# A change to a kernel

A Trainium2 kernel in raw Bass for eight cores. Each change is traced through the code before it is run; then its result is given, and at the end why.

## The inputs

From the reference program:

~~~python
D_MODEL = 1024
BATCH = 1
SEQ = 16384
DEPTH = 1
DEC_BATCH = 8
DEC_SEQ = 32
PAST_LEN = 4096
CHUNK = 64
MIX_WIDTH = D_MODEL
CONV_WIDTH = MIX_WIDTH // 2
CONV_HEADS = 8
CONV_K = 3
CONV_HIST = CONV_K - 1
POOL_WIDTH = MIX_WIDTH - CONV_WIDTH
POOL_WINDOWS = (2, 4, 8, 16)
POOL_GROUPS = len(POOL_WINDOWS)
POOL_GROUP = POOL_WIDTH // POOL_GROUPS
POOL_HIST = max(POOL_WINDOWS) - 1
IN_COLS = 3 * CONV_WIDTH + POOL_WIDTH
D_FF = 4 * D_MODEL
PLE_DIM = 256
EPS = 1e-6
kernel_name = "hybrid_conv_pool_streaming_encoder_step"
def setup_inputs(seed: int = 0) -> dict:
    key = jax.random.key(seed)
    ks = jax.random.split(key, 24)
    f32 = jnp.float32
    nrm = lambda k, s, sc: jax.random.normal(k, s, f32) * sc
    gain = lambda k, s: 1.0 + 0.05 * jax.random.normal(k, s, f32)
    return {
        "x_prompt": nrm(ks[0], (BATCH, SEQ, D_MODEL), 1.0),
        "x_sample": nrm(ks[1], (DEC_BATCH, DEC_SEQ, D_MODEL), 1.0),
        "state_conv": nrm(ks[2], (DEPTH, DEC_BATCH, CONV_HIST, CONV_WIDTH), 1.0),
        "state_pool": nrm(ks[3], (DEPTH, DEC_BATCH, POOL_HIST, POOL_WIDTH), 1.0),
        "p_prompt": nrm(ks[4], (DEPTH, BATCH, SEQ, PLE_DIM), 1.0),
        "p_sample": nrm(ks[5], (DEPTH, DEC_BATCH, DEC_SEQ, PLE_DIM), 1.0),
        "g_mix": gain(ks[6], (DEPTH, D_MODEL)),
        "w_in": nrm(ks[7], (DEPTH, D_MODEL, IN_COLS), D_MODEL ** -0.5),
        "w_conv": nrm(ks[8], (DEPTH, CONV_K, CONV_WIDTH), CONV_K ** -0.5),
        "w_pool": nrm(ks[9], (DEPTH, POOL_GROUPS, POOL_GROUP, POOL_GROUP), POOL_GROUP ** -0.5),
        "pool_scale": gain(ks[10], (DEPTH, POOL_WIDTH)),
        "w_out": nrm(ks[11], (DEPTH, MIX_WIDTH, D_MODEL), MIX_WIDTH ** -0.5),
        "g_mlp": gain(ks[12], (DEPTH, D_MODEL)),
        "w_up": nrm(ks[13], (DEPTH, D_MODEL, D_FF), D_MODEL ** -0.5),
        "w_down": nrm(ks[14], (DEPTH, D_FF, D_MODEL), D_FF ** -0.5),
        "g_ple": gain(ks[15], (DEPTH, D_MODEL)),
        "w_ple": nrm(ks[16], (DEPTH, PLE_DIM, D_MODEL), PLE_DIM ** -0.5),
        "w_ple_gate": nrm(ks[17], (DEPTH, D_MODEL, D_MODEL), D_MODEL ** -0.5),
        "g_final": gain(ks[18], (D_MODEL,)),
    }
~~~

## The kernel

This version passes the check below. Parts that the changes do not touch are left out, as marked.

~~~python
import contextlib
import numpy as np
import concourse.bass as bass
import concourse.mybir as mybir
from concourse.bass_utils import run_bass_kernel_spmd
F32 = mybir.dt.float32
BF16 = mybir.dt.bfloat16
AF = mybir.ActivationFunctionType
ALU = mybir.AluOpType
NCORES = 8
D = 1024
KD = 8
NPT = 2048
NSAMP = 32
NTOK = NPT + NSAMP
NHALO = 16
NT = 5
TS = (416, 416, 416, 416, 416)
OFF = tuple(sum(TS[:t]) for t in range(NT + 1))
assert OFF[NT] == NTOK
TW0 = TS[0] + NHALO
TM = max(TS)
L = NT - 1
LASTP = TS[L] - NSAMP
DFF = 4096
NB = 8
FB = DFF // NB
NI4 = D // 256
EPS = 1e-6
WINDOWS = (2, 4, 8, 16)
ARENA_BYTES = 212736
ZORDER = [("u", 0), ("u", 1), ("u", 2), ("u", 3), ("v", 0), ("v", 1), ("c", 0), ("c", 1), ("b", 0), ("b", 1),
          ("v", 2), ("v", 3), ("c", 2), ("c", 3), ("b", 2), ("b", 3)]
ZBASE = {"b": 0, "c": 512, "v": 1024, "u": 1536}
CHUNK_COLS = tuple(ZBASE[kind] + 128 * c for kind, c in ZORDER[::2])
NCST = 16 + 64 + 68 + 32
TREE_ON_POOL = (
# ... lines 38 to 43 left out
TREE_S_ON_POOL = {(0, 0), (2, 0), (2, 1), (2, 2), (3, 0), (3, 1), (3, 2), (3, 3)}
MS = (352, 352, 344, 344, 344, 344)
NM = len(MS)
MO = tuple(sum(MS[:m]) for m in range(NM + 1))
MM = max(MS)
PAIRS = NM // 2
assert MO[NM] == NTOK
NORMS = ((0, 0), (1, 0), (2, 0), (3, 0), (4, 0), (0, 1), (1, 1), (2, 1), (3, 1), (4, 1), (5, 1),
         (0, 2), (1, 2), (0, 3), (1, 3), (2, 2), (3, 2), (2, 3), (4, 2), (5, 2), (3, 3), (4, 3))
NI = {tg: m for m, tg in enumerate(NORMS)}
SECOND = {(5, 2), (4, 3)}
BEFORE = {m: max(i for i in range(m) if (NORMS[i] in SECOND) == (tg in SECOND)) if tg not in ((0, 0), (5, 2)) else 0 for tg, m in NI.items()}
GATES_IN = ((), (0, 1), (2,))
GATES_AT = 14
LM = NM - 1
UPS = [(p, c, h) for p in range(PAIRS) for ss in ([(0, 1), *((q,) for q in range(2, 8))] if p == 0 else [(q,) for q in range(8)])
       for h in range(2) for q in ss for c in range(4 * q, 4 * q + 4)]
UI = {u: i for i, u in enumerate(UPS)}
UPP = len(UPS) // PAIRS
M1, M2, M6, M5, M7, M3, M4 = range(7)
DORD = [(i, j) for i in range(D // 256) for j in range(7)]
DORD.remove((1, M1))
DORD.insert(2, (1, M1))
DI = {ij: n for n, ij in enumerate(DORD)}
XDONE = 28 * PAIRS
class Seen:
    def __init__(self, h):
        self.h, self.top = h, {}
    def wait_ge(self, sem, n):
        if self.top.get(sem, 0) < n:
            self.top[sem] = n
            self.h.wait_ge(sem, n)
class Bump:
    def __init__(self, base, limit):
        self.p = base
        self.limit = limit
    def take(self, nbytes):
        nbytes = (nbytes + 31) // 32 * 32
        o = self.p
        self.p += nbytes
        assert self.p <= self.limit, ("SBUF arena overflow", self.p, self.limit)
        return o
class Ctx:
    pass
def build_program():
    nc = bass.Bass("TRN2", target_bir_lowering=False)
    stack = contextlib.ExitStack()
    def din(name, shape):
        return nc.dram_tensor(name, list(shape), F32, kind="ExternalInput").ap()
    def dout(name, shape):
        return nc.dram_tensor(name, list(shape), F32, kind="ExternalOutput").ap()
    def sem(name):
        return stack.enter_context(nc.semaphore(name))
# ... lines 97 to 105 left out
    arena = stack.enter_context(nc.sbuf_tensor("arena", [128, ARENA_BYTES // 4], F32))
    PS = [stack.enter_context(nc.psum_tensor("ps%d" % i, [128, 512], F32)) for i in range(8)]
    ACCB = 6
    def vf32(off, n):
        return arena[:, off // 4: off // 4 + n]
    def vbf(off, n):
        return arena[:, off // 4: off // 4 + n // 2].bitcast(BF16)
    per = Bump(0, ARENA_BYTES)
    W = [TW0] + list(TS[1:])
    X = vf32(per.take(KD * (NHALO + NTOK) * 4), KD * (NHALO + NTOK)).rearrange("p (k n) -> p k n", k=KD)
# ... lines 116 to 122 left out
    RT = [vf32(per.take(TW0 * 4), TW0) for _ in range(4)]
    RM = [vf32(per.take(MM * 4), MM) for _ in range(4)]
# ... lines 125 to 127 left out
    RING = [vbf(win_o + 8192 * q, 4096) for q in range(4)]
    BT = 2 * 16 * MM
    T_o = per.take(6656 + 2 * KD * TW0)
    HA_o = (T_o + 6656, T_o)
    HZ = [vbf(HA_o[i], KD * W[i]).rearrange("p (k n) -> p k n", k=KD) for i in range(2)]
    SQ_o = per.take(KD * TM * 4)
    TMP = [vf32(per.take(MM * 4), MM) for _ in range(6)]
    assert per.p >= T_o + 3 * BT
    U_o = per.p
    def hm(m):
        return vbf(T_o + m % 2 * 2 * KD * MM, KD * MS[m]).rearrange("p (k n) -> p k n", k=KD)
    r = Bump(U_o, ARENA_BYTES)
    mix1_o = r.take(2 * KD * TM)
    CP, CS = Ctx(), Ctx()
    def piece(k, size, dt=4):
        o = r.take(k * size * dt)
        return (vf32(o, k * size) if dt == 4 else vbf(o, k * size)).rearrange("p (k n) -> p k n", k=k)
# ... lines 145 to 154 left out
    MIX = [vbf(o, KD * TM).rearrange("p (k n) -> p k n", k=KD) for o in (mix0_o, mix1_o)]
# ... lines 156 to 159 left out
    NS = [vbf(N_o + 4096 * i, 2048).rearrange("p (k n) -> p k n", k=16) for i in range(2)]
    wple = vbf(q.take(4096), 2048).rearrange("p (k n) -> p k n", k=2)
    PT = [vbf(q.take(4 * MM), 2 * MM).rearrange("p (k n) -> p k n", k=2) for _ in range(2)]
    R3 = [vf32(q.take(MM * 4), MM) for _ in range(2)]
    FH = [F_o[key] + 16 * MM for key in ((0, 0), (1, 0), (0, 1), (1, 1))]
    WG = [[vbf(o, 2048).rearrange("p (c k n) -> p c k n", c=2, k=KD) for o in os_] for os_ in (FH, [win_o + 4096 * i for i in range(4)])]
    TMG = [vf32(o + 4096, MM) for o in FH]
    def units(off, p):
        return vbf(off, 16 * MS[2 * p]).rearrange("p (k n) -> p k n", k=16)
    def FB_(p, par, half):
        return units(F_o[par, half], p)
    def TB(p, j):
        return FB_(p, 0, 1) if j == 3 else units(T_o + BT * {2: 0, 1: 1, 4: 2}[j], p)
    g = Bump(U_o, U_o + 4 * BT)
    HG = [vbf(o, KD * MM).rearrange("p (k n) -> p k n", k=KD) for o in (N_o, SQ_o, N_o, T_o, T_o + 2 * KD * MM, N_o)]
    SQA = vf32(SQ_o, KD * TM)
    SQ = SQA[:, 0:7 * TW0].rearrange("p (k n) -> p k n", k=7)
    SQB = vf32(g.take(KD * TM * 4), KD * TM)
    PT.append(vbf(g.take(4 * MM), 2 * MM).rearrange("p (k n) -> p k n", k=2))
    TMG_LAST = [vf32(g.take(MM * 4), MM) for _ in range(6)]
    def xt_(t, full=False):
        return X[:, :, 0 if full and t == 0 else NHALO + OFF[t]:NHALO + OFF[t] + TS[t]]
    def xs(t, k, full=False):
        return xt_(t, full)[:, k, :]
    def xm(m, k):
        return X[:, k, NHALO + MO[m]:NHALO + MO[m] + MS[m]]
    def xm4(m, half):
        return X[:, 4 * half:4 * half + 4, NHALO + MO[m]:NHALO + MO[m] + MS[m]]
    def width(t, g):
        return MS[t] if g else W[t]
    def tmg(m, d):
        b = TMG if m <= GATES_IN[2][-1] else TMG_LAST
        return b[(8 * m + d) % len(b)][:, 0:MS[m]], len(b)
    def scale_at(t, g):
        if g == 0:
            return RT[2 * (t % 2)]
        if g == 1:
            return RM[t % 4]
        if g == 2:
            return RT[t % 4]
        return R3[t % 2]
    def hg(m):
        return HG[m][:, :, 0:MS[m]]
    def sq_at(t, g):
        return SQB if (t, g) in SECOND else SQA
# ... lines 205 to 214 left out
    z_mm = {kind: sem("z_mm_" + kind) for kind in "uvcb"}
    pm_mm, o_mm, n_mm, u_mm, d_mm, g_mm = (sem(s + "_mm") for s in ("pm", "o", "n", "u", "d", "g"))
    sq0, sq0v, sq0a = sem("sq0"), sem("sq0v"), sem("sq0a")
    sq, nadd, nsum = sem("sq"), [sem("nadd0"), sem("nadd1")], sem("nsum")
# ... lines 219 to 235 left out
    BANK = {}
    def nth(p, i, j):
        return 28 * p + DI[i, j] + 1
    def tree_at(c, k):
        return c * (c + 1) // 2 + k
    def taken(kind, t, c):
        return [(z_ev[kind], 4 * t + c + 1)] + ([(z_ev_s[kind], c + 1)] if t == L else [])
    def tensor(h):
        pe = Seen(h)
        busy, kept, rot = [[] for _ in range(8)], {ACCB, ACCB + 1}, [0]
        def bank(name, evicted):
            while rot[0] % 8 in kept:
                rot[0] += 1
            b = rot[0] % 8
            rot[0] += 1
            for s, n in busy[b]:
                pe.wait_ge(s, n)
            busy[b] = evicted
            BANK[name] = b
            return PS[b]
        def z(t, i):
            kind, c = ZORDER[i]
            ps = bank(("z", t, kind, c), taken(kind, t, c))
            pe.wait_ge(win_in[i // 2], 16)
            for k in range(KD):
                pe.wait_ge(xg[t], k + 1 if (t, i) == (0, 0) else KD)
                m = h.matmul(ps[:, 0:W[t]], lhsT=win[:, i // 2, k, i % 2 * 128:i % 2 * 128 + 128], rhs=HZ[t % 2][:, k, 0:W[t]],
                             start=(k == 0), stop=(k == 7))
            m.then_inc(z_mm[kind], 1)
        def pm(t, c):
            ps = bank(("pm", t, c), [(pm_ev, 4 * t + c + 1)])
            pe.wait_ge(wpl_in, 16)
            pe.wait_ge(diff, 4 * t + c + 1)
            if t == 0:
                pe.wait_ge(fix, 2 * c + 2)
            n = LASTP if t == L else TS[t]
            m = h.matmul(ps[:, 0:n], lhsT=wpl[:, c, :], rhs=CP.dT[:, c, 0:n], start=True, stop=True)
            if t == L:
                pe.wait_ge(diff_s, c + 1)
                m = h.matmul(ps[:, LASTP:TS[t]], lhsT=wpl[:, c, :], rhs=CS.dT[:, c, :], start=True, stop=True)
            m.then_inc(pm_mm, 1)
        def o(t, d):
            ps = bank(("o", t, d), [(o_ev, 8 * t + d + 1)])
            pe.wait_ge(wout_in[d // 4], 16)
            pe.wait_ge(pm_ev, 4 * t + 4)
            pe.wait_ge(z_ev["b"], 4 * t + 4)
            if t == L:
                pe.wait_ge(z_ev_s["b"], 4)
            for i, k in enumerate((4, 5, 6, 7, 0, 1, 2, 3)):
                m = h.matmul(ps[:, 0:TS[t]], lhsT=wout[:, d // 4, k, (d % 4) * 128:(d % 4) * 128 + 128], rhs=MIX[t % 2][:, k, 0:TS[t]],
                             start=(i == 0), stop=(i == 7))
            m.then_inc(o_mm, 1)
        def total(t, g):
            m, n = NI[t, g], width(t, g)
            ps = bank(("n", t, g), [(y_done, 8 * t + 8)] if g == 3 else [(gh_done, KD * (t + 1))] if g == 2 and t >= 4 else [(ln, m + 1)])
            pe.wait_ge(ones_set, 1)
            pe.wait_ge(nsum, m)
            h.matmul(ps[:, 0:n], lhsT=ones, rhs=scale_at(t, g)[:, 0:n], start=True, stop=True).then_inc(n_mm, 1)
        def up(u):
            p, c, half = UPS[u]
            m, n = 2 * p + half, 16 * p + c // 4
            ps = bank(("u", u), [(relu, u + 1)])
            pe.wait_ge(ring_in[n % 4], 16 * (n // 4 + 1))
            w = RING[n % 4].rearrange("p (k n) -> p k n", k=KD)
            for k in range(KD):
                pe.wait_ge(h_done, KD * m + k + 1)
                mm = h.matmul(ps[:, 0:MS[m]], lhsT=w[:, k, c % 4 * 128:c % 4 * 128 + 128], rhs=hm(m)[:, k, :], start=(k == 0), stop=(k == 7))
            mm.then_inc(u_mm, 1)
# ... lines 304 to 341 left out
        def embed(m, d):
            ps = bank(("e", m, d), [(x_ev if m == LM and d >= 6 else g_mul, 8 * m + d + 1)])
            pe.wait_ge(ple_in, 16)
            pe.wait_ge(p_in[m], 16)
            for k in range(2):
                h.matmul(ps[:, 0:MS[m]], lhsT=wple[:, k, d * 128:(d + 1) * 128], rhs=PT[2 if m == LM else m % 2][:, k, 0:MS[m]], start=(k == 0), stop=(k == 1))
        def gate(m, d):
            embed(m, d)
            ps = bank(("g", m, d), [(g_sig, 8 * m + d + 1)])
            at = [p for p in range(PAIRS) if m in GATES_IN[p]]
            pe.wait_ge(gate_in[d // 2], 16 * (at[0] if at else PAIRS))
            w = WG[0 if at else 1][d // 2]
            for k in range(KD):
                pe.wait_ge(gh_done, KD * m + k + 1)
                mm = h.matmul(ps[:, 0:MS[m]], lhsT=w[:, d % 2, k, :], rhs=hg(m)[:, k, :], start=(k == 0), stop=(k == 7))
            mm.then_inc(g_mm, 1)
        def quarter(ps, q):
            a = (0, 2, 4, 6)[q]
            pe.wait_ge(ones_set, 1)
            pe.wait_ge(sq0a, q + 1)
            m = h.matmul(ps[:, 0:TW0], lhsT=ones, rhs=SQ[:, a, :], start=(q == 0), stop=(q == 3))
            if q == 3:
                m.then_inc(n_mm, 1)
        def warm(k, times):
            pe.wait_ge(xg[0], k + 1)
            for _ in range(times):
                h.matmul(PS[ACCB + 1][:, 0:TS[0]], lhsT=HZ[0][:, k, 0:128], rhs=HZ[0][:, k, 0:TS[0]], start=True, stop=True)
# ... lines 369 to 449 left out
        for k in range(KD):
# ... lines 451 to 456 left out
            m = h.matmul(ps[:, 0:MS[LM]], lhsT=ones, rhs=SQA[:, k * TM:k * TM + MS[LM]], start=(k == 0), stop=(k == 7))
        m.then_inc(n_mm, 1)
    def adder(e, h, t, g, half, part):
        m, n, sqs = NI[t, g], width(t, g), sq_at(t, g)
        base = 4 * half * TM
        if part < 2:
            w = (2 * n, n)[part]
            e.wait_ge(sq, 2 * m - 1 + half)
            e.wait_ge(nadd[half], 2 * (m - 1) + part)
            h.tensor_tensor(out=sqs[:, base:base + w], in0=sqs[:, base:base + w], in1=sqs[:, base + w:base + 2 * w], op=ALU.add).then_inc(nadd[half], 1)
            return
        e.wait_ge(nadd[0], 2 * m)
        e.wait_ge(nadd[1], 2 * m)
        if g == 0 and t >= 2:
            e.wait_ge(acc, 4 * (t - 1))
        if g == 1 and t >= 4:
            e.wait_ge(h_done, KD * (t - 3))
        if g == 2:
            e.wait_ge(z_ev["b"], 4 * NT)
            e.wait_ge(z_ev_s["b"], 4)
            e.wait_ge(gh_done, KD * (t - 3) if t >= 4 else 0)
        if g == 3 and t < 2:
            e.wait_ge(o_mm, 8 * NT)
        if g == 3 and t >= 2:
            e.wait_ge(scale, NI[t - 2, 3] + 1)
        h.tensor_tensor(out=scale_at(t, g)[:, 0:n], in0=sqs[:, 0:n], in1=sqs[:, 4 * TM:4 * TM + n], op=ALU.add).then_inc(nsum, 1)
    def tree_add(e, h, t, c, k, sample=False):
# ... lines 484 to 499 left out
    def vector(h):
        v = Seen(h)
        def ev(t, kind, c, sample=False):
            C, N = (CS, NSAMP) if sample else (CP, LASTP if t == L else TS[t])
# ... lines 504 to 530 left out
        def dif(t, c, sample=False):
            C, n = (CS, NSAMP) if sample else (CP, LASTP if t == L else TS[t])
            v.wait_ge(tree_s if sample else tree, (0 if sample else 10 * t) + tree_at(c, c) + 1)
            if t and not sample:
                v.wait_ge(pm_mm, 4 * (t - 1) + c + 1)
            h.scalar_tensor_tensor(out=C.dT[:, c, 0:n], in0=C.S[:, c % 2, 15:15 + n], scalar=1.0 / WINDOWS[c], in1=C.U[:, c, 15:15 + n],
                                   op0=ALU.mult, op1=ALU.subtract).then_inc(diff_s if sample else diff, 1)
# ... lines 538 to 552 left out
        def add(t, c, k, sample=False):
            if (c, k) not in (TREE_S_ON_POOL if sample else TREE_ON_POOL[t]):
                tree_add(v, h, t, c, k, sample)
        def o_add(t, d):
            v.wait_ge(o_mm, 8 * t + d + 1)
            h.tensor_tensor(out=xs(t, d), in0=xs(t, d), in1=PS[BANK["o", t, d]][:, 0:TS[t]], op=ALU.add).then_inc(o_ev, 1)
        def state_out(C, n, which, done):
            v.wait_ge(z_ev_s["c"] if C is CS else z_ev["c"], 4 if C is CS else 4 * NT)
            h.tensor_copy(out=C.so[:, :, 0:2], in_=C.hcv[:, :, n:n + 2]).then_inc(done, 1)
        def state_out2(C, n, done):
            v.wait_ge(z_ev_s["u"] if C is CS else z_ev["u"], 4 if C is CS else 4 * NT)
            v.wait_ge(done, 1)
            h.tensor_copy(out=C.so[:, :, 2:17], in_=C.U[:, :, n:n + 15]).then_inc(done, 1)
        def xh(m, k):
            p = m // 2
            v.wait_ge(scale, NI[m, 1] + 1)
            v.wait_ge(o_ev, 8 * (m if p == 0 else 3 if p == 1 else 4) + (8 if p else k + 1))
            if p == 0:
                v.wait_ge(z_mm["b"], 4 * (L + m))
            else:
                v.wait_ge(d_mm, nth(p - 1, NI4 - 1, M6))
            h.scalar_tensor_tensor(out=hm(m)[:, k, :], in0=xm(m, k), scalar=gcol[:, 1, k:k + 1], in1=RM[m % 4][:, 0:MS[m]],
                                   op0=ALU.mult, op1=ALU.mult).then_inc(h_done, 1)
        def up_relu(u):
            n = MS[2 * UPS[u][0]]
            v.wait_ge(u_mm, u + 1)
            v.wait_ge(f_done, u - 5)
            h.tensor_scalar_max(out=TMP[u % 6][:, 0:n], in0=PS[BANK["u", u]][:, 0:n], scalar1=0.0).then_inc(relu, 1)
        def hidden_sum(p, j, q):
# ... lines 582 to 589 left out
            else:
                v.wait_ge(t_sum[2], 4 * p + q + 1)
                v.wait_ge(nsum, NI[((5, 1), (1, 3), (2, 3))[p]])
                a, b = FB_(p, 1, 1) if j == 1 else FB_(p, 1, 0), TB(p, 2)
            h.tensor_tensor(out=TB(p, j)[:, ks, :], in0=a[:, ks, :], in1=b[:, ks, :], op=ALU.add if j == 2 else ALU.subtract).then_inc(t_sum[j], 1)
# ... lines 595 to 621 left out
        def d_add(p, i, j):
            n = MS[2 * p]
            v.wait_ge(d_mm, nth(p, i, j))
            v.wait_ge(o_ev, 8 * NT)
            if j in (M2, M7, M3):
                v.wait_ge(d_ev, nth(p, i, {M2: M1, M7: M5, M3: M6}[j]))
            x = xm(2 * p + (j in (M6, M5, M7, M3)), 2 * i + (j in (M5, M7, M4)))
            ps = PS[BANK[{M2: "a", M5: "c", M3: "c"}.get(j, "b"), p, i]][:, 0:n]
            h.tensor_tensor(out=x, in0=x, in1=ps, op=ALU.add).then_inc(d_ev, 1)
        def gh(m, k):
            v.wait_ge(scale, NI[m, 2] + 1)
            v.wait_ge(d_ev, 28 * (m // 2 + 1))
            v.wait_ge(d_mm, nth(m // 2, NI4 - 1, M7) if m < 3 else nth(PAIRS - 1, NI4 - 1, M6 if m < 5 else M7))
            h.scalar_tensor_tensor(out=hg(m)[:, k, :], in0=xm(m, k), scalar=gcol[:, 2, k:k + 1], in1=(PS[BANK["n", m, 2]] if m >= 4 else scale_at(m, 2))[:, 0:MS[m]],
                                   op0=ALU.mult, op1=ALU.mult).then_inc(gh_done, 1)
        def g_prod(m, d):
            v.wait_ge(g_sig, 8 * m + d + 1)
            ps, sig = PS[BANK["e", m, d]][:, 0:MS[m]], tmg(m, d)[0]
            h.tensor_tensor(out=ps if m == LM and d >= 6 else sig, in0=ps, in1=sig, op=ALU.mult).then_inc(g_mul, 1)
        def y(m, k):
            v.wait_ge(scale, NI[m, 3] + 1)
            h.scalar_tensor_tensor(out=xm(m, k), in0=xm(m, k), scalar=gcol[:, 3, k:k + 1], in1=PS[BANK["n", m, 3]][:, 0:MS[m]],
                                   op0=ALU.mult, op1=ALU.mult).then_inc(y_done, 1)
# ... lines 645 to 723 left out
        for t in (2, 3):
# ... lines 725 to 733 left out
            if t == 3:
                adder(v, h, 0, 1, 0, 0)
            ev(t, "v", 1)
            if t == 3:
# ... lines 738 to 773 left out
            if t == 3:
                adder(v, h, 1, 1, 0, 1)
            ev(t, "b", 1)
            second_half(t, ev, tap, o_add)
# ... lines 778 to 843 left out
        o_add(t - 1, 7)
        tap(t, 2, 2)
        xh(0, 6)
        ev(t, "c", 3)
        tap(t, 2, 3)
        ev(t, "c", 3, True)
        state_out(CP, LASTP, 0, so_done)
        xh(0, 7)
        tap(t, 3, 1)
        tap(t, 2, 1, True)
        tap(t, 3, 2)
        tap(t, 2, 2, True)
        tap(t, 3, 3)
        tap(t, 2, 3, True)
        ev(t, "b", 2)
        state_out2(CP, LASTP, so_done)
        tap(t, 3, 1, True)
        ev(t, "b", 3)
        tap(t, 3, 2, True)
        ev(t, "b", 2, True)
        tap(t, 3, 3, True)
        up_relu(0)
        ev(t, "b", 3, True)
        up_relu(1)
        state_out(CS, NSAMP, 0, so_done_s)
        state_out2(CS, NSAMP, so_done_s)
        for u in range(2, 8):
            up_relu(u)
            if u >= 4:
                xh(1, u - 4)
        for k in range(4, 8):
            xh(1, k)
        for d in range(KD):
            o_add(L, d)
        for p in range(PAIRS):
            for u in range(8 if p == 0 else 0, UPP):
                up_relu(UPP * p + u)
                if GATES_IN[p]:
                    m, two = 2 * p - 2, len(GATES_IN[p]) == 2
                    if 9 <= u < 13 or (two and 17 <= u < 21):
                        for k in range(2):
                            gh(m + (u >= 17), 2 * (u - (17 if u >= 17 else 9)) + k)
                    if u in (2, 6):
                        adder(v, h, m + (u == 6), 2, 0, 0)
                        adder(v, h, m + (u == 6), 2, 0, 1)
                    if u in (3, 7):
                        adder(v, h, m + (u == 7), 2, 1, 0)
                        adder(v, h, m + (u == 7), 2, 1, 1)
                        adder(v, h, m + (u == 7), 2, 0, 2)
                    g = u - GATES_AT - 1
                    if 0 <= g < 8 * len(GATES_IN[p]):
                        g_prod(m + g // 8, g % 8)
                    if u == 34 or (two and u == 39):
                        adder(v, h, m + (u == 39), 3, 0, 0)
                        adder(v, h, m + (u == 39), 3, 0, 1)
                    if u == 35 or (two and u == 40):
                        adder(v, h, m + (u == 40), 3, 1, 0)
                        adder(v, h, m + (u == 40), 3, 1, 1)
                        adder(v, h, m + (u == 40), 3, 0, 2)
                    if 40 < u < 45 or (two and 45 <= u < 49):
                        for k in range(2):
                            y(m + (u >= 45), 2 * (u - (45 if u >= 45 else 41)) + k)
                if u in (33, 37, 52):
                    hidden_sum(p, 3, (33, 37, 52).index(u))
                if u == 58:
                    weight_sum(p, 0, 3)
                if u == 60:
                    weight_sum(p, 0, 2)
                if u in (61, 62):
                    hidden_sum(p, 2, u - 61)
            hidden_sum(p, 3, 3)
            hidden_sum(p, 2, 2)
            hidden_sum(p, 2, 3)
            last_pair = p + 1 == PAIRS
            for i, j in DORD:
                d_add(p, i, j)
                if (i, j) == (0, M1):
                    hidden_sum(p, 1, 0)
                    weight_sum(p, 0, 1)
                    hidden_sum(p, 1, 1)
                if (i, j) == (0, M2):
                    hidden_sum(p, 1, 2)
                    hidden_sum(p, 1, 3)
                if (i, j) == (1, M1):
                    weight_sum(p, 0, 4)
                if (i, j) == (0, M6):
                    hidden_sum(p, 4, 0)
                    hidden_sum(p, 4, 1)
                if (i, j) == (0, M5):
                    hidden_sum(p, 4, 2)
                    hidden_sum(p, 4, 3)
                if i and j == M2:
                    weight_sum(p, i, 4)
                if i < NI4 - 1 and j == M7:
                    weight_sum(p, i + 1, 3)
                    weight_sum(p, i + 1, 2)
                if i < NI4 - 1 and j == M3:
                    weight_sum(p, i + 1, 1)
                if i == NI4 - 1 and j in (M6, M5, M7, M3, M4):
                    for q in {M6: range(3), M5: range(3, 7), M7: range(7, 10), M3: range(10, 13), M4: range(13, 16)}[j]:
                        if last_pair:
                            if q < 8:
                                gh(3, q)
                        else:
                            xh(2 * p + 2 + q // 8, q % 8)
        for half, part in ((0, 0), (0, 1), (1, 0), (1, 1), (0, 2)):
            adder(v, h, 4, 2, half, part)
        for d in range(KD):
            g_prod(3, d)
            if d >= 3 and d < 7:
                gh(4, 2 * d - 6)
                gh(4, 2 * d - 5)
            if d == 6:
                adder(v, h, 5, 2, 0, 0)
                adder(v, h, 5, 2, 0, 1)
        adder(v, h, 5, 2, 1, 0)
        adder(v, h, 5, 2, 1, 1)
        adder(v, h, 5, 2, 0, 2)
        for d in range(KD):
            g_prod(4, d)
            if d >= 5:
                for k in {5: (0, 1), 6: (2, 3, 4), 7: (5, 6, 7)}[d]:
                    gh(5, k)
        for d in range(KD):
            y(3, d)
            g_prod(5, d)
        n = MS[LM]
        for d in (6, 7):
            v.wait_ge(g_mul, 8 * LM + d + 1)
            v.wait_ge(x_ev, 8 * LM + d)
            h.tensor_tensor(out=xm(LM, d), in0=xm(LM, d), in1=PS[BANK["e", LM, d]][:, 0:n], op=ALU.add).then_inc(x_ev, 1)
        v.wait_ge(x_ev, 8 * NM)
        v.wait_ge(nsum, NI[3, 3])
        v.wait_ge(n_mm, NI[3, 3] + 1)
        h.tensor_tensor(out=SQA[:, 7 * TM:7 * TM + n], in0=xm(LM, 7), in1=xm(LM, 7), op=ALU.mult).then_inc(fsqd, 1)
        for k in range(5):
            y(LM - 1, k)
        for k in (0, 2, 4, 6, 7):
            v.wait_ge(fin_ps, 1)
            v.wait_ge(fsq, 4)
            v.wait_ge(fsqp, 3)
            h.scalar_tensor_tensor(out=xm(LM, k), in0=xm(LM, k), scalar=gcol[:, 3, k:k + 1], in1=PS[BANK["n", LM, 3]][:, 0:n],
                                   op0=ALU.mult, op1=ALU.mult).then_inc(yv, 1)
    def second_half(t, ev, tap, o_add):
        o_add(t - 1, 4)
        ev(t, "v", 2)
        o_add(t - 1, 5)
        ev(t, "v", 3)
        o_add(t - 1, 6)
        ev(t, "c", 2)
        tap(t, 2, 1)
        o_add(t - 1, 7)
        tap(t, 2, 2)
        ev(t, "c", 3)
        tap(t, 2, 3)
        ev(t, "b", 2)
        tap(t, 3, 1)
        tap(t, 3, 2)
        tap(t, 3, 3)
        ev(t, "b", 3)
    def scalar(h):
        a = Seen(h)
        def times_g(t, k):
            if t:
                a.wait_ge(x_in[t][k // 4], 16)
            else:
                a.wait_ge(x0_in[k // 2], 16)
            if t >= 2:
                a.wait_ge(z_mm["b"], 4 * (t - 1))
            a.wait_ge(cst_in, 16)
            h.activation(out=HZ[t % 2][:, k, 0:W[t]], in_=xs(t, k, True), func=AF.Copy, scale=gcol[:, 0, k:k + 1]).then_inc(xg[t], 1)
        def squares(t, g, half):
            m, n = NI[t, g], width(t, g)
            if g == 0:
                a.wait_ge(x_in[t][half], 16)
            elif g == 1:
                a.wait_ge(o_ev, 8 * (0, 1, 2, 3, 4, 4)[t] + 4 * half + 4)
            elif g == 2:
                a.wait_ge(d_ev, 28 * (t // 2 + 1))
                a.wait_ge(d_mm, 28 * (t // 2 + 1))
            else:
                a.wait_ge(x_ev, 8 * t + 4 * half + 4)
                a.wait_ge(g_mm, 8 * (GATES_IN[t // 2 + 1][-1] + 1) if t < 3 else 0)
            a.wait_ge(nsum, BEFORE[m])
            if m == 1:
                a.wait_ge(n_mm, 1)
            out = sq_at(t, g)[:, 4 * half * TM:4 * half * TM + 4 * n].rearrange("p (k n) -> p k n", k=4)
            h.activation(out=out, in_=xm4(t, half) if g else xt_(t, True)[:, 4 * half:4 * half + 4, :], func=AF.Square).then_inc(sq, 1)
        def root(t, g):
            m, n = NI[t, g], width(t, g)
            dst, ps = scale_at(t, g)[:, 0:n], PS[BANK["n", t, g]][:, 0:n]
            a.wait_ge(eps_set, 1)
            a.wait_ge(n_mm, m + 1)
            h.activation(out=dst, in_=ps, func=AF.Ln, bias=epsb[:, 0:1]).then_inc(ln, 1)
            a.wait_ge(ln, m + 1)
            h.activation(out=ps if g == 3 or (g == 2 and t >= 4) else dst, in_=dst, func=AF.Exp, scale=-0.5).then_inc(scale, 1)
            if g == 0:
                a.wait_ge(scale, m + 1)
                if t >= 2:
                    a.wait_ge(z_ev["v"], 4 * (t - 1))
                h.activation(out=RT[2 * (t % 2) + 1][:, 0:n], in_=dst, func=AF.Square).then_inc(scale2, 1)
        def roll_u(t, c):
            a.wait_ge(diff, 4 * t + c + 1)
            if t == 0:
                a.wait_ge(fix, 2 * c + 2)
            h.copy(out=CP.U[:, c, 0:15], in_=CP.U[:, c, TS[t]:TS[t] + 15]).then_inc(keep_u, 1)
        def roll_c(t, c):
            a.wait_ge(taps, 2 * (4 * t + c) + 2)
            h.copy(out=CP.hcv[:, c, 0:2], in_=CP.hcv[:, c, TS[t]:TS[t] + 2]).then_inc(keep_c, 1)
        def tap_0(t, c, sample=False):
            C, n, mo = (CS, NSAMP, LASTP) if sample else (CP, LASTP if t == L else TS[t], 0)
            b = 0 if sample else 4 * t
            a.wait_ge((z_ev_s if sample else z_ev)["c"], b + c + 1)
            a.wait_ge(acc_s if sample else acc, b + c - 1)
            if sample:
                a.wait_ge(acc, 4 * L + c + 1)
            if t == L:
                a.wait_ge(acc_s, c - 1)
            a.wait_ge(hist_set, 2)
            if t == 0 and c == 1:
                a.wait_ge(z_mm["u"], 1)
            h.activation(out=PS[ACCB + c % 2][:, mo:mo + n], in_=C.hcv[:, c, 0:n], func=AF.Copy,
                         scale=ccol[:, c:c + 1]).then_inc(tap0_s if sample else tap0, 1)
        def pool_mix(t, c):
            a.wait_ge(pm_mm, 4 * t + c + 1)
            a.wait_ge(o_mm, 8 * (t - 1))
            h.activation(out=MIX[t % 2][:, 4 + c, 0:TS[t]], in_=PS[BANK["pm", t, c]][:, 0:TS[t]], func=AF.Copy,
                         scale=ccol[:, 12 + c:13 + c]).then_inc(pm_ev, 1)
        def hidden(u):
            p, c, half = UPS[u]
            n = MS[2 * p]
            a.wait_ge(relu, u + 1)
            if u < 8:
                a.wait_ge(diff, 4 * NT)
                a.wait_ge(o_mm, 8 * L)
            else:
                a.wait_ge(o_mm, 8 * NT)
            if GATES_IN[p] and c >= 16:
# ... lines 1082 to 1084 left out
        def sigmoid(m, d):
            out, n = tmg(m, d)
            a.wait_ge(g_mm, 8 * m + d + 1)
            a.wait_ge(x_ev, 8 * m + d + 1 - n)
            h.activation(out=out, in_=PS[BANK["g", m, d]][:, 0:MS[m]], func=AF.Sigmoid).then_inc(g_sig, 1)
# ... lines 1090 to 1116 left out
        roll_u(1, 0)
        pool_mix(0, 2)
        roll_c(0, 3)
        pool_mix(0, 3)
        roll_u(1, 1)
        roll_u(1, 2)
        squares(2, 0, 0)
        tap_0(1, 0)
        for k in range(3):
            times_g(2, k)
        squares(2, 0, 1)
        tap_0(1, 1)
        for k in range(3, 8):
            times_g(2, k)
        roll_c(1, 0)
        roll_c(1, 1)
        squares(3, 0, 0)
        roll_u(1, 3)
        squares(3, 0, 1)
        tap_0(1, 2)
        root(2, 0)
        roll_c(1, 2)
        tap_0(1, 3)
        for t in (2, 3):
            for k in range(3):
                times_g(t + 1, k)
            pool_mix(t - 1, 0)
            for k in range(3, 5):
                times_g(t + 1, k)
            pool_mix(t - 1, 1)
            for k in range(5, 7):
                times_g(t + 1, k)
            pool_mix(t - 1, 2)
            times_g(t + 1, 7)
            pool_mix(t - 1, 3)
            roll_c(t - 1, 3)
            roll_u(t, 0)
            squares(*((4, 0) if t == 2 else (0, 1)), 0)
            roll_u(t, 1)
            squares(*((4, 0) if t == 2 else (0, 1)), 1)
            roll_u(t, 2)
            tap_0(t, 0)
            if t == 2:
                roll_c(t, 0)
            tap_0(t, 1)
            if t == 3:
                roll_c(t, 0)
                squares(1, 1, 0)
                squares(1, 1, 1)
                roll_c(t, 1)
                roll_u(t, 3)
                squares(2, 1, 0)
            else:
                roll_u(t, 3)
                roll_c(t, 1)
            root(t + 1, 0)
            tap_0(t, 2)
            if t == 3:
                squares(2, 1, 1)
            if t == 2:
                roll_c(t, 2)
            tap_0(t, 3)
        roll_c(3, 2)
        roll_c(3, 3)
        for c in range(4):
            pool_mix(3, c)
        root(0, 1)
        tap_0(4, 0)
        tap_0(4, 1)
        tap_0(4, 0, True)
        tap_0(4, 1, True)
        root(1, 1)
        tap_0(4, 2)
        tap_0(4, 3)
        tap_0(4, 2, True)
        tap_0(4, 3, True)
        for u in range(4):
            hidden(u)
        for c in range(4):
            pool_mix(L, c)
        for u in range(4, 8):
            hidden(u)
        root(2, 1)
        for p in range(PAIRS):
            for v in range(8 if p == 0 else 0, UPP):
                hidden(UPP * p + v)
                if p == 0 and v in (12, 26, 40):
                    for half in range(2):
                        squares({12: 3, 26: 4, 40: 5}[v], 1, half)
                if p == 0 and v in (30, 44, 58):
                    root({30: 3, 44: 4, 58: 5}[v], 1)
                if GATES_IN[p]:
                    m = 2 * p - 2
                    if v in (0, 4):
                        for half in range(2):
                            squares(m + (v == 4), 2, half)
                    if v in (8, 12):
                        root(m + (v == 12), 2)
                    g = v - GATES_AT - 1
                    if 0 <= g < 8 * len(GATES_IN[p]):
                        sigmoid(m + g // 8, g % 8)
                    if v in (39, 44)[:len(GATES_IN[p])]:
                        root(m + (v == 44), 3)
                    if v in (31, 36)[:len(GATES_IN[p])]:
                        for half in range(2):
                            squares(m + (v == 36), 3, half)
        for half in range(2):
            squares(4, 2, half)
        for m in (3, 4):
            for d in range(KD):
                sigmoid(m, d)
                if m == 3 and d in (4, 5):
                    squares(5, 2, d - 4)
                if (m, d) in ((3, 3), (4, 4)):
                    root(m + 1, 2)
                if m == 4 and d == 1:
                    squares(3, 3, 1)
                if (m, d) == (3, 7) or (m, d) == (4, 6):
                    squares(m, 3, 0)
                if m == 4 and d == 7:
                    root(3, 3)
        n = MS[LM]
        def final_square(k):
            a.wait_ge(x_ev, 8 * LM + k + 1)
            a.wait_ge(nsum, NI[3, 3])
            h.activation(out=SQA[:, k * TM:k * TM + n], in_=xm(LM, k), func=AF.Square).then_inc(fsq, 1)
        def final_g(k):
            a.wait_ge(x_ev, 8 * LM + k + 1)
            if k == 1:
                a.wait_ge(fsq, 2)
            else:
                a.wait_ge(fsqp, k - 2)
            h.activation(out=xm(LM, k), in_=xm(LM, k), func=AF.Copy, scale=gcol[:, 3, k:k + 1]).then_inc(ya, 1)
        def gain_4(k):
            a.wait_ge(sq, 2 * NI[4, 3])
            h.activation(out=xm(4, k), in_=xm(4, k), func=AF.Copy, scale=gcol[:, 3, k:k + 1]).then_inc(ya_4, 1)
        for d in range(KD):
            sigmoid(LM, d)
            if d == 1:
                squares(LM - 1, 3, 1)
            if d in (2, 3, 6):
                gain_4({2: 5, 3: 6, 6: 7}[d])
            if d == 4:
                final_square(0)
            if d == 5:
                final_square(1)
                final_g(1)
            if d == 6:
                final_square(2)
        root(LM - 1, 3)
        a.wait_ge(scale, NI[4, 3] + 1)
        h.activation(out=R3[0][:, 0:MS[4]], in_=R3[0][:, 0:MS[4]], func=AF.Exp, scale=-0.5).then_inc(sb_4, 1)
        final_square(6)
        final_g(3)
        final_g(5)
        rt, ps = R3[LM % 2], PS[BANK["n", LM, 3]][:, 0:n]
        a.wait_ge(n_mm, len(NORMS) + 1)
        a.wait_ge(scale, NI[3, 3] + 1)
        h.activation(out=rt[:, 0:n], in_=ps, func=AF.Ln, bias=epsb[:, 0:1]).then_inc(ln, 1)
        a.wait_ge(ln, len(NORMS) + 1)
        h.activation(out=ps, in_=rt[:, 0:n], func=AF.Exp, scale=-0.5).then_inc(fin_ps, 1)
        a.wait_ge(fin_ps, 1)
        h.activation(out=rt[:, 0:n], in_=rt[:, 0:n], func=AF.Exp, scale=-0.5).then_inc(fin_sb, 1)
        for k in (6, 7):
            a.wait_ge(yp_4, k - 4)
            h.dma_start(out=yt[4][:, k * MS[4]:(k + 1) * MS[4]], in_=xm(4, k)).then_inc(stored, 16)
        for k in (1, 3, 5):
            a.wait_ge(yp, (k + 1) // 2)
            h.dma_start(out=yt[LM][:, k * n:(k + 1) * n], in_=xm(LM, k)).then_inc(stored, 16)
    def gpsimd(h):
        p = Seen(h)
        loaded = [0]
        def load_win(i):
            h.dma_start(out=win[:, i, :, :], in_=w_in[i].rearrange("p (k n) -> p k n", k=KD)).then_inc(win_in[i], 16)
        def load(count=1):
            for n in range(loaded[0], loaded[0] + count):
                p_, i = divmod(n, 16)
                if n < 4:
                    p.wait_ge(z_mm["u"], 4 * NT)
                    if n >= 1:
                        p.wait_ge(z_mm["v"], 4 * L + (2 if n == 1 else 4))
                        p.wait_ge(z_mm["c"], 4 * L + (4 if n == 3 else 2))
                    if n >= 2:
                        p.wait_ge(z_mm["b"], 4 * L + (4 if n == 3 else 2))
                else:
                    was, j = divmod(n - 4, 16)
                    if j < 8:
                        p.wait_ge(u_mm, UI[was, 4 * j + 3, 1] + 1)
                    else:
                        p.wait_ge(d_mm, nth(was, (j - 8) // 2, M4 if j % 2 else M5))
                src = w_up[i] if i < 8 else w_down[(i - 8) // 2, i % 2]
                h.dma_start(out=RING[n % 4], in_=src).then_inc(ring_in[n % 4], 16)
            loaded[0] += count
        def load_p(m):
            if m < 2:
                p.wait_ge(o_mm, 8 * NT)
            elif m < LM:
                p.wait_ge(g_mm, 8 * (m - 1))
            else:
                p.wait_ge(d_mm, XDONE)
            h.dma_start(out=PT[2 if m == LM else m % 2][:, :, 0:MS[m]], in_=ppt[m].rearrange("p (k n) -> p k n", k=2)).then_inc(p_in[m], 16)
        def load_gate(p_, i):
            p.wait_ge(d_mm, nth(p_ - 1, NI4 - 1, (M1, M2, M7, M3)[i]))
            h.dma_start(out=WG[0][i], in_=w_gate[i].rearrange("p (c k n) -> p c k n", c=2, k=KD)).then_inc(gate_in[i], 16)
        def add(t, c, k, sample=False):
            if (c, k) in (TREE_S_ON_POOL if sample else TREE_ON_POOL[t]):
                tree_add(p, h, t, c, k, sample)
        def repair(c, j):
            tmp = CP.S[:, 1 - c % 2, 15:31]
            if j == 0:
                p.wait_ge(cst_in, 16)
                p.wait_ge(tree, tree_at(c, c) + 1)
                h.tensor_tensor(out=tmp, in0=CP.S[:, c % 2, 15:31], in1=invc[:, c, :], op=ALU.mult).then_inc(fix, 1)
            else:
                p.wait_ge(fix, 2 * c + 1)
                p.wait_ge(diff, c + 1)
                h.tensor_tensor(out=CP.dT[:, c, 0:16], in0=tmp, in1=CP.U[:, c, 15:31], op=ALU.subtract).then_inc(fix, 1)
        def g_add(m, d):
            p.wait_ge(g_mul, 8 * m + d + 1)
            h.tensor_tensor(out=xm(m, d), in0=xm(m, d), in1=tmg(m, d)[0], op=ALU.add).then_inc(x_ev, 1)
        def norm_adds(t, g, *parts):
            for half, part in parts:
                adder(p, h, t, g, half, part)
        for i in range(8):
            if i == 0:
                p.wait_ge(x0_in[0], 16)
            load_win(i)
            if i in (2, 3):
                f = i - 2
                h.dma_start(out=xt_(1)[:, 4 * f:4 * f + 4, :],
                            in_=xt[1][:, 4 * f * TS[1]:(4 * f + 4) * TS[1]].rearrange("p (k n) -> p k n", k=4)).then_inc(x_in[1][f], 16)
        h.dma_start(out=wpl, in_=w_pool.rearrange("p (g n) -> p g n", g=4)).then_inc(wpl_in, 16)
        for i in range(2):
            h.dma_start(out=wout[:, i, :, :], in_=w_out[i].rearrange("p (k n) -> p k n", k=KD)).then_inc(wout_in[i], 16)
        add(0, 0, 0)
        repair(0, 0)
        repair(0, 1)
        add(0, 1, 1)
        repair(1, 0)
        repair(1, 1)
        add(0, 2, 0)
        norm_adds(1, 0, (0, 0))
        repair(2, 0)
        norm_adds(1, 0, (0, 1))
        repair(2, 1)
        add(0, 3, 1)
        norm_adds(1, 0, (1, 0))
        repair(3, 0)
        norm_adds(1, 0, (1, 1))
        repair(3, 1)
        norm_adds(1, 0, (0, 2))
        for c in range(4):
            for k in range(c + 1):
                add(1, c, k)
        norm_adds(2, 0, (0, 0), (0, 1), (1, 0), (1, 1), (0, 2))
        norm_adds(3, 0, (0, 0), (1, 0), (0, 1), (1, 1), (0, 2))
        add(2, 1, 1)
        add(2, 2, 0)
        add(2, 2, 2)
        norm_adds(4, 0, (0, 0), (1, 0))
        add(2, 3, 2)
        norm_adds(4, 0, (0, 1))
        add(2, 3, 3)
        norm_adds(4, 0, (1, 1), (0, 2))
        add(3, 0, 0)
        add(3, 1, 1)
        add(3, 2, 0)
        add(3, 2, 2)
        norm_adds(0, 1, (0, 1), (1, 0), (1, 1))
        add(3, 3, 1)
        norm_adds(0, 1, (0, 2))
        add(3, 3, 3)
        norm_adds(1, 1, (0, 0), (1, 0), (1, 1), (0, 2))
        norm_adds(2, 1, (0, 0), (0, 1), (1, 0), (1, 1), (0, 2))
        add(4, 0, 0, True)
        add(4, 1, 0)
        add(4, 1, 1)
        load()
        add(4, 2, 0)
        for k in range(3):
            add(4, 2, k, True)
        add(4, 2, 2)
        for k in range(4):
            add(4, 3, k, True)
        add(4, 3, 0)
        add(4, 3, 2)
        load(3)
        load(2)
        ALLP = ((0, 0), (1, 0), (0, 1), (1, 1), (0, 2))
        norm_adds(3, 1, *ALLP)
        p.wait_ge(o_mm, 8 * NT)
        h.dma_start(out=wple, in_=w_ple.rearrange("p (k n) -> p k n", k=2)).then_inc(ple_in, 16)
        load_p(0)
        load_p(1)
        load()
        norm_adds(4, 1, *ALLP)
        load(2)
        norm_adds(5, 1, *ALLP)
        load(7)
        for p_ in range(1, PAIRS):
            load(2)
            load_gate(p_, 0)
            load_gate(p_, 1)
            load()
            load_gate(p_, 2)
            load_gate(p_, 3)
            load()
            load(2)
            for m in GATES_IN[p_]:
                for d in range(KD):
                    g_add(m, d)
                load()
            if p_ == 1:
                load_p(2)
                load_p(3)
            else:
                load()
            load(8)
        p.wait_ge(d_mm, nth(PAIRS - 1, 2, M4))
        for i in range(4):
            h.dma_start(out=WG[1][i], in_=w_gate[i].rearrange("p (c k n) -> p c k n", c=2, k=KD)).then_inc(gate_in[i], 16)
        load_p(4)
        load_p(5)
        for m in (3, 4, 5):
            if m == 3:
                for d in range(7):
                    g_add(3, d)
                norm_adds(3, 3, (0, 0))
                g_add(3, 7)
                norm_adds(3, 3, (0, 1))
            else:
                g_add(m, 0)
                norm_adds(m - 1, 3, (1, 0))
                g_add(m, 1)
                norm_adds(m - 1, 3, (1, 1), (0, 2))
                g_add(m, 2)
                g_add(m, 3)
            if m == 4:
                g_add(m, 4)
                norm_adds(m, 3, (0, 0))
                g_add(m, 5)
                norm_adds(m, 3, (0, 1))
                g_add(m, 6)
                g_add(m, 7)
        n = MS[LM]
        def square(k, done):
            h.tensor_tensor(out=SQA[:, k * TM:k * TM + n], in0=xm(LM, k), in1=xm(LM, k), op=ALU.mult).then_inc(done, 1)
        p.wait_ge(nsum, NI[3, 3])
        p.wait_ge(x_ev, 8 * LM + 4)
        square(3, fsqp)
        g_add(LM, 4)
        g_add(LM, 5)
        p.wait_ge(x_ev, 8 * LM + 5)
        square(4, fsqp)
        p.wait_ge(x_ev, 8 * LM + 6)
        square(5, fsqp)
        for i, k in enumerate((5, 6, 7)):
            p.wait_ge(ya_4, i + 1)
            p.wait_ge(sb_4, 1)
            h.tensor_tensor(out=xm(4, k), in0=xm(4, k), in1=R3[0][:, 0:MS[4]], op=ALU.mult).then_inc(yp_4, 1)
        for i, k in enumerate((1, 3, 5)):
            p.wait_ge(ya, i + 1)
            p.wait_ge(fin_sb, 1)
            h.tensor_tensor(out=xm(LM, k), in0=xm(LM, k), in1=R3[LM % 2][:, 0:n], op=ALU.mult).then_inc(yp, 1)
    def sync(h):
        s = Seen(h)
        h.dma_start(out=cst, in_=cstd).then_inc(cst_in, 16)
        for q in range(4):
            h.dma_start(out=X[:, 2 * q:2 * q + 2, 0:TW0], in_=xt[0][:, 2 * q * TW0:(2 * q + 2) * TW0].rearrange("p (k n) -> p k n", k=2)).then_inc(x0_in[q], 16)
        for t in range(2, NT):
            if t == 2:
                s.wait_ge(wout_in[0], 16)
            else:
                s.wait_ge(x_in[t - 1][0], 16)
                s.wait_ge(x_in[t - 1][1], 16)
            for f in range(2):
                h.dma_start(out=xt_(t)[:, 4 * f:4 * f + 4, :],
                            in_=xt[t][:, 4 * f * TS[t]:(4 * f + 4) * TS[t]].rearrange("p (k n) -> p k n", k=4)).then_inc(x_in[t][f], 16)
        s.wait_ge(so_done, 2)
        h.dma_start(out=st_p.rearrange("p (c n) -> p c n", c=4), in_=CP.so).then_inc(stored, 16)
        s.wait_ge(so_done_s, 2)
        h.dma_start(out=st_s.rearrange("p (c n) -> p c n", c=4), in_=CS.so).then_inc(stored, 16)
        def store(m, k):
            s.wait_ge(y_done, 8 * m + k + 2)
            h.dma_start(out=yt[m][:, k * MS[m]:(k + 2) * MS[m]].rearrange("p (k n) -> p k n", k=2),
                        in_=X[:, k:k + 2, NHALO + MO[m]:NHALO + MO[m] + MS[m]]).then_inc(stored, 16)
        for m in range(LM):
            for k in range(0, KD if m < LM - 1 else 4, 2):
                store(m, k)
        n = MS[LM]
        s.wait_ge(y_done, 8 * 4 + 5)
        h.dma_start(out=yt[4][:, 4 * MS[4]:5 * MS[4]], in_=xm(4, 4)).then_inc(stored, 16)
        s.wait_ge(yp_4, 1)
        h.dma_start(out=yt[4][:, 5 * MS[4]:6 * MS[4]], in_=xm(4, 5)).then_inc(stored, 16)
        for i, k in enumerate((0, 2, 4, 6, 7)):
            s.wait_ge(yv, i + 1)
            h.dma_start(out=yt[LM][:, k * n:(k + 1) * n], in_=xm(LM, k)).then_inc(stored, 16)
        s.wait_ge(stored, 16 * (2 + 4 * (LM - 1) + 6 + KD))
    with nc.Block() as block:
        block.tensor(tensor)
        block.sync(sync)
        block.gpsimd(gpsimd)
        block.scalar(scalar)
        block.vector(vector)
    stack.close()
    return nc
def _cst(core, w_conv, pool_scale, sconv, spool, gains):
    out = np.empty((128, NCST), np.float32)
    out[:, 0:12] = w_conv.reshape(12, 128).T
    out[:, 12:16] = pool_scale.reshape(4, 128).T
    for g, w in enumerate(WINDOWS):
        cnt = np.minimum(np.arange(16) + 1, w) if core == 0 else np.full(16, w)
        out[:, 16 + 16 * g:32 + 16 * g] = (1.0 / cnt.astype(np.float32))[None, :]
    hist = np.concatenate([sconv, spool], axis=0).reshape(17, 4, 128)
    out[:, 80:148] = hist.transpose(2, 1, 0).reshape(128, 68)
    out[:, 148:180] = np.stack(gains).reshape(32, 128).T
    return out
def _rows(w, k):
    return np.ascontiguousarray(w.reshape(k, 128, -1).transpose(1, 0, 2).reshape(128, -1))
def kernel(x_prompt, x_sample, state_conv, state_pool, p_prompt, p_sample, g_mix, w_in, w_conv,
           w_pool, pool_scale, w_out, g_mlp, w_up, w_down, g_ple, w_ple, w_ple_gate, g_final):
    f = lambda a: np.ascontiguousarray(np.asarray(a, dtype=np.float32))
    xpr = f(x_prompt)[0]; xsm = f(x_sample); ppr = f(p_prompt)[0, 0]; psmp = f(p_sample)[0]
    sc = f(state_conv)[0]; spl = f(state_pool)[0]
    wi = f(w_in)[0]; wo = f(w_out)[0]; wu = f(w_up)[0]; wd = f(w_down)[0]
    gains = [f(g_mix)[0], f(g_mlp)[0], f(g_ple)[0], f(g_final)]
    shared = {
        "w_in": np.stack([_rows(wi[:, c:c + 256], 8) for c in CHUNK_COLS]),
        "w_out": np.stack([_rows(wo[:, 512 * h:512 * (h + 1)], 8) for h in range(2)]),
        "w_up": np.stack([_rows(wu[:, FB * j:FB * (j + 1)], 8) for j in range(NB)]),
        "w_down": np.ascontiguousarray(wd.reshape(16, 2, 128, NI4, 256).transpose(3, 1, 2, 0, 4).reshape(NI4, 2, 128, 4096)),
        "w_ple": _rows(f(w_ple)[0], 2), "w_gate": np.ascontiguousarray(f(w_ple_gate)[0].reshape(KD, 128, 4, 2, 128).transpose(2, 1, 3, 0, 4).reshape(4, 128, 2048)),
        "w_pool": np.ascontiguousarray(f(w_pool)[0].transpose(1, 0, 2).reshape(128, 512)),
    }
    in_maps = []
    for c in range(NCORES):
        m = dict(shared)
        halo = xpr[c * NPT - NHALO:c * NPT] if c > 0 else np.zeros((NHALO, D), np.float32)
        tok = np.concatenate([xpr[c * NPT:(c + 1) * NPT], xsm[c]], axis=0)
        for t in range(NT):
            rows = tok[OFF[t]:OFF[t + 1]]
            m["xt%d" % t] = _rows((rows if t else np.concatenate([halo, rows], axis=0)).T, KD)
        pt = np.concatenate([ppr[c * NPT:(c + 1) * NPT], psmp[c]], axis=0)
        for t in range(NM):
            m["ppt%d" % t] = _rows(pt[MO[t]:MO[t + 1]].T, 2)
        m["cst"] = _cst(c, f(w_conv)[0], f(pool_scale)[0], sc[c], spl[c], gains)
        in_maps.append(m)
    nc = build_program()
    res = run_bass_kernel_spmd(nc, in_maps, core_ids=list(range(NCORES)))
    rs = res.results
# ... lines 1567 to 1570 left out
    def state(a):
        return np.ascontiguousarray(a.reshape(128, 4, 17).transpose(2, 1, 0).reshape(17, 512))
# ... lines 1573 to 1577 left out
~~~

## The check

Each version is built for the chip and then run in the instruction-level simulator with its race detector on. The run must end, and the outputs must be finite and agree with the reference within bounds. A version can fail by a data race, a semaphore race, a deadlock, NaN or inf, wrong values, a read of memory that it has not written, or a refusal by the build. The simulator fills memory that was never written with NaN and refuses most reads of bytes that still belong to an earlier tile. The race detector takes semaphore waits and drains, with what follows from them, as order. Queue order serves between TensorE's matmuls and transposes, except in the row-tile case below; on another engine it does not order a compute instruction's write after an earlier compute instruction's read, whatever the distance. It also counts as data races, when nothing orders them, two engines on one PSUM bank and 32-partition quadrant, reads included; two matmuls from different row tiles of one tiling mode into one bank and quadrant; and two Pool instructions in which different Q7 cores both read or both write the same 16 partitions, the cores being counted from each operand's start partition. A wait on an engine's compute instruction covers its earlier compute instructions. Most reads of SBUF or PSUM bytes last written under another tensor's name are refused, padding included.

## Change 1, to the kernel above

~~~diff
--- before.py
+++ after.py
@@ -956,14 +956,12 @@
             if d == 6:
                 adder(v, h, 5, 2, 0, 0)
                 adder(v, h, 5, 2, 0, 1)
-        adder(v, h, 5, 2, 1, 0)
-        adder(v, h, 5, 2, 1, 1)
-        adder(v, h, 5, 2, 0, 2)
         for d in range(KD):
+            if d < 3:
+                adder(v, h, 5, 2, *((1, 0), (1, 1), (0, 2))[d])
             g_prod(4, d)
-            if d >= 5:
-                for k in {5: (0, 1), 6: (2, 3, 4), 7: (5, 6, 7)}[d]:
-                    gh(5, k)
+            for k in {4: (0, 1, 2, 3), 5: (4, 5), 6: (6, 7)}.get(d, ()):
+                gh(5, k)
         for d in range(KD):
             y(3, d)
             g_prod(5, d)
@@ -1229,7 +1227,7 @@
                     squares(5, 2, d - 4)
                 if (m, d) in ((3, 3), (4, 4)):
                     root(m + 1, 2)
-                if m == 4 and d == 1:
+                if m == 4 and d == 3:
                     squares(3, 3, 1)
                 if (m, d) == (3, 7) or (m, d) == (4, 6):
                     squares(m, 3, 0)
~~~

### Trace

1. Hunks in order. (a) `vector`: the three remaining adders of norm (5,2), parts (1,0), (1,1), (0,2), move from before the `g_prod(4, d)` loop to just before `g_prod(4,0)`, `g_prod(4,1)`, `g_prod(4,2)`; these touch SQB, RT[1], `nadd`, `nsum`. (b) `gh(5,k)` moves from d=5,6,7 (2,3,3) to d=4,5,6 (4,2,2); this touches HG[5] at `N_o`, bank ("n",5,2), `gh_done`. (c) `scalar`: `squares(3,3,1)` moves from after `sigmoid(4,1)` to after `sigmoid(4,3)`; this touches SQA's upper half and `sq`.

2. Numbers. In `NORMS`, (4,2)=18, (5,2)=19, (3,3)=20, (4,3)=21. Norm 0 bypasses `nsum`, so norm m leaves `nsum` at m and each `nadd` at 2m.

3. Do the moved adders keep their counts? Part (1,0) waits `sq` 38, supplied by `squares(5,2,1)` after `sigmoid(3,5)`. Part (1,1) waits `nadd[1]` 37, and (0,2) waits both at 38. Half 0 was finished at `g_prod(3,6)`. Pool's (3,3) parts wait `nadd` 38 before raising either to 39, so those waits keep their meaning. RT[1]'s guard `gh_done` 16 is long past.

4. Can Pool stall the new loop? Pool runs `g_add(4,0)`, then (3,3) part (1,0) with `sq>=40`, now after `sigmoid(4,3)`. That sigmoid needs `x_ev >= 32+3+1-6 = 30`, while Pool has already reached 33. `sigmoid(4,2)` needs 29, `sigmoid(4,6)` needs 33. `squares(3,3,1)` itself needs `x_ev` 32 and `nsum` 18, both earlier. `squares(4,3,0)` after `sigmoid(4,6)` needs `x_ev` 36, given by `g_add(4,3)`, after Pool's three adders have run. No cycle among these three queues.

5. Does vector wait too early for the scale? `gh(5,0)` after `g_prod(4,4)` waits `scale` 20, from `root(5,2)`, which scalar issues after `sigmoid(4,4)` and before `sigmoid(4,5)`. Vector needs only `g_sig` 37 before it, so scalar reaches the root without help from `g_prod(4,5)`. The four, two, two split covers k=0..7 once. Column 5 finishes before `g_prod(4,7)`, so `gh_done` still ends at 48.

6. HG[5] lies at `N_o`, formerly weight sums and HG[2]. Its `d_mm` wait for `nth(2,3,M7)` is inside `gh` and travels with it. TensorE in-order completion, as the Trainium skill states for matmuls, puts gate(2) reads before that count if they were issued earlier, as pair 2's interleaving in `GATES_IN` indicates. RM or RT is not read; bank ("n",5,2) is written by the root's Exp before `scale` 20. Same bank with two engines is ordered by that wait.

7. `nsum` has two raisers here: vector for 19, Pool for 20. Formerly Pool's `g_add(4,1)` waited `g_mul` 34, which covered the vector adder (0,2). Now (0,2) follows `g_prod(4,1)`, so `g_mul` 34 does not cover it, and `nadd[1]` 38 does not either. Pool's (3,3) part (0,2) itself never waits `nsum`. Is another chain present? It needs `sq` 40, after `sigmoid(4,3)`, hence `g_mm` 36, hence matmul gate(4,3). If `total(5,2)` stands before gate(4,3) on TensorE, its `nsum` 19 wait precedes all of that, and Pool cannot raise early. The move of the squares from d=1 to d=3 supplies exactly this chain; at d=1 it would reach only gate(4,1).

8. The opposite danger: `total(5,2)` before gate(4,1) would deadlock, since `nsum` 19 now follows `g_prod(4,1)`, which needs gate(4,1). `total(3,3)` before gate(4,3) would also deadlock through `sq` 40. The TensorE tail order is in lines 369 to 449, left out. Printed evidence: `root(5,2)` follows `sigmoid(4,4)`, and `root(3,3)` follows `sigmoid(4,7)`, which fits totals placed in the middle and late in the gate(4) run.

9. SQB's reuse: `squares(4,3,0)` waits `nsum` 19 and comes after `root(5,2)`, whose `n_mm` 20 follows `total(5,2)`'s own wait. With step 7's chain, the adder's read of SQB is closed. SQA's reuse by `squares(3,3,1)` is closed by `nsum` 18.

10. Weighing: no printed line shows a cycle or an unguarded access. The riskiest change is the later vector `nsum` increment beside Pool's; the line that closes it is `pe.wait_ge(nsum, m)` in `total(5,2)` ahead of gate(4,3), joined to the moved squares, with its place unprinted. A semaphore race is the leading alternative, a deadlock the next. A pass is the forecast.

Verdict before the run: it passes the check (chance of passing: 66 in 100).

### Result

The version failed with a semaphore race.

~~~text
SemaphoreRace: Pool (I-5897) increments semaphore 159:nsum from 19 to 20 and is not ordered after PE (I-5161)'s wait for it >= 19, which can be met by DVE (I-8857) (incremented it to 19) and also by this update: on hardware the wait may pass after either.
~~~

## Trying a fix

Step 7 names this race: PE's wait for 19 is `total(5,2)`, DVE's 19 the moved part `(0, 2)`, Pool's 20 that part of norm (3,3). Its assumed `total` before gate(4,3) fails. Pool must wait for 19 first, which also protects `squares(4,3,0)`'s wait.

~~~diff
--- before.py
+++ after.py
@@ -476,4 +476,6 @@
             e.wait_ge(z_ev_s["b"], 4)
             e.wait_ge(gh_done, KD * (t - 3) if t >= 4 else 0)
+        if (t, g) == (3, 3):
+            e.wait_ge(nsum, m - 1)
         if g == 3 and t < 2:
             e.wait_ge(o_mm, 8 * NT)
~~~

Pool's 20 now follows the increments up to 19, as the lost `g_mul` 34 chain once ensured. Vector's last (5,2) adder needs only `g_prod(4,1)` and its own counts, while Pool has already passed `g_add(4,1)`, so the new wait closes no printed cycle. Norm (4,3)'s 21 follows in Pool's queue. The remaining risk is the unprinted TensorE order against the earlier `gh(5, k)`. Chance of passing: 88 in 100.

The patched version passed the check.

The run bears out that ordering Pool's 20 after DVE's 19 is enough, though order after PE's wait would also have served, and no hidden fault showed; it was not run on a chip. The patch cures the fault and keeps every move, giving up only Pool's freedom to run its last (3,3) adder before DVE's. "which also protects `squares(4,3,0)`'s wait" adds nothing: `x_ev` 36 already put both increments before it. Splitting Pool's `norm_adds` call for a wait on `nsum` 19 would also do.

## Why change 1 failed

An increment is safe beside a wait for a lower count when it is ordered after that wait or after the increments which the wait counted. The first kernel had the second order: DVE ran its adder before `g_prod(4, 0)`, and Pool's `g_add(4, 1)` waited for the later `g_prod(4, 1)`.

A chip could be harmed: `total(5, 2)` could read RT[1] before DVE writes it and give a wrong scale. The Trainium skill's architecture page says engines synchronize only through semaphores. DVE would probably win, since Pool still has adders to run after `nadd[1]` 38, but this is inferred; no chip was run.

The trace in hindsight. Step 7 went wrong. It saw that `g_mul` 34 "does not cover it" and then closed the gap with "The move of the squares from d=1 to d=3 supplies exactly this chain". That rested on a place not printed, so it was a condition and no proof. The printed lines already showed the loss: DVE's (0,2) after `g_prod(4, 1)`, and Pool's (0,2) with no wait on `nsum`.

Step 10 named the semaphore race as the leading alternative but let the assumed chain decide. Step 9 leaned on it too; SQB's reuse is closed otherwise: `squares(4,3,0)` waits `x_ev` 36, hence `g_add(4,3)`, `g_prod(4,3)` and the DVE adder before it. The deadlocks feared in step 8 are absent from the patched version, which ran to its end. The other counts recomputed, such as 40 for `sq` and 37 for `g_sig`, hold.

To carry over. When an instruction that raises a semaphore shared by two engines moves past another whose own count the other engine waits for, check that the other engine's next increment is still ordered after the moved one or after the waits it serves. A chain that depends on an unprinted position does not close that check.
